# A change to a kernel

A Trainium2 kernel in raw Bass. Each change is traced through the code before it is run; then its result is given, and at the end why.

## The inputs

From the reference program:

~~~python
D_MODEL = 1024
BATCH = 1
SEQ = 256
DEPTH = 1
EPS = 1e-6
GRID_W = 64
D_MIX = D_MODEL
GLA_HEADS = 4
GLA_DK = 64
GLA_DV = 128
GLA_KEY_WIDTH = GLA_HEADS * GLA_DK
GLA_WIDTH = GLA_HEADS * GLA_DV
GLA_GATE_RANK = 16
GLA_GATE_NORM = 16.0
GLA_CHUNK = 64
ATT_HEADS = 8
ATT_KV_HEADS = 2
ATT_HEAD_DIM = 64
ATT_WIDTH = ATT_HEADS * ATT_HEAD_DIM
ATT_KV_WIDTH = ATT_KV_HEADS * ATT_HEAD_DIM
Q_BLOCK = 128
ROPE_THETA = 10000.0
N_GROUPS = 8
EXPERTS_PER_GROUP = 8
N_EXPERTS = N_GROUPS * EXPERTS_PER_GROUP
TOP_K = 2
D_EXPERT = 512
MOE_BLOCK = 128
IN_SIZES = (GLA_KEY_WIDTH, GLA_KEY_WIDTH, GLA_WIDTH, GLA_WIDTH,
            GLA_GATE_RANK, GLA_GATE_RANK,
            ATT_WIDTH, ATT_KV_WIDTH, ATT_KV_WIDTH)
D_IN = 2336
N_MEM = 256
NORM_EPS = 1e-6
NEG_INF = -1e30
MIX_WIDTH = D_MODEL
MOBA_WIDTH = MIX_WIDTH // 2
RET_WIDTH = MIX_WIDTH - MOBA_WIDTH
MOBA_HEAD_DIM = 64
MOBA_HEADS = MOBA_WIDTH // MOBA_HEAD_DIM
MOBA_BLOCK = 256
MOBA_TOPK = 3
MOBA_Q_BLOCK = 32
def setup_inputs(seed=0):
    out = dict(first_inputs(seed))
    for name, value in second_inputs(seed + 1).items():
        if name != "x":
            out[name + "_2"] = value
    return out
def setup_inputs(seed=0):
    import zlib
    import numpy as np
    out = dict(_drawn_inputs(seed))
    spreads = {}
    factors = {'gla_up_fwd_bias': 2.936,
     'gla_out_gain': 3.78,
     'q_norm_gain': 2.859,
     'k_norm_gain': 2.768,
     'b_group': 4.863,
     'b_expert': 5.897,
     'att_out_gain': 4.025,
     'norm2_gain': 2.816}
    for name, (base, spread) in spreads.items():
        noise = np.random.default_rng([zlib.crc32(name.encode()), seed]).standard_normal(out[name].shape)
        drawn = base * np.exp(spread * noise) if base else spread * noise
        out[name] = __import__('jax').numpy.asarray(drawn.astype(out[name].dtype))
    for name, factor in factors.items():
        out[name] = (out[name] * factor).astype(out[name].dtype)
    return out
~~~

## The kernel

This version passes the check below. Parts that the changes do not touch are left out, as marked.

~~~python
from contextlib import ExitStack
import numpy as np
import concourse.bass as bass
from concourse import mybir
F32 = mybir.dt.float32
I32 = mybir.dt.int32
ALU = mybir.AluOpType
ACT = mybir.ActivationFunctionType
AX = mybir.AxisListType
P = 128
SEQ, D = 256, 1024
TT = SEQ // P
KD = D // P
EPS = 1e-6
GLA_H, GLA_DK, GLA_DV, GLA_CHUNK, GLA_RANK = 4, 64, 128, 64, 16
GATE_NORM = 16.0
GQA_H, GQA_KV, HD = 8, 2, 64
NG, EPG, NE, F_EXP = 8, 8, 64, 512
D_IN = 2336
# ... lines 20 to 26 stand in the diff
POST_RING = len(POST_SLOTS)
MOBA_H, RET_H, RET_DK, RET_DV = 8, 4, 64, 128
CROSS_H, CROSS_D = 4, 256
D_FF = 2816
# ... lines 31 to 37 left out
RING, SLOT = 6, 4096
# ... lines 39 to 49 left out
MOE_UNITS = [(part, q) for q in range(BATCH) for part in ("gate", "up", "down")]
assert len(MOE_UNITS) == 2 * RING
def shape_constants():
# ... lines 53 to 83 left out
    at, n = {}, 0
    for name, a in cols.items():
        at[name] = (n, n + a.shape[1])
        n += a.shape[1]
    c1 = np.concatenate([np.asarray(a, f) for a in cols.values()], 1)
# ... lines 89 to 110 left out
def build(nc, t_in, consts, out):
    c1_at, c2_at = consts["c1_at"], consts["c2_at"]
    with ExitStack() as ctx:
        def sb(name, cols, dt=F32):
            return ctx.enter_context(nc.sbuf_tensor(name, [P, cols], dt))
        sems, counted = {}, {}
        for signal, stages in (
# ... lines 118 to 120 left out
                ("tp", "n1 mm mix n2 pm mix2 pc pf"),
                ("Ta", "n1 mm mix n2 pm mix2 pc cmix pf"),
                ("Tv", "n1 mm mix n2 pm mix2 pc cmix pf")):
            base = 0
            for group in stages.split():
                names = group.split("+")
# ... lines 127 to 134 stand in the diff
                    counted[f"{stage}_{signal}"] = ("all_" + signal, base, 1)
                    base += n
        for signal in ("sc", "nm", "exp", "scaled", "ptp", "PT", "pv"):
            for stage, base in (("gqa", 0), ("moba", 8), ("cross", 14)):
                counted[f"{stage}_{signal}"] = ("attention_" + signal, base, 1)
        for signal, name in (("gs_mm", "sc"), ("gs_tp", "ptp"), ("gs_act", "exp"), ("gs_dve", "PT")):
            counted[signal] = ("attention_" + name, 22, 1)
        for signal, base in (("gu_mm", 0), ("down_mm", 4), ("down_fin", 8)):
            counted[signal] = ("ffn_mm", base, 1)
        for signal, name, base in (("w1_second", "late_in0", 0), ("w1_third", "late_in1", 0),
# ... lines 145 to 157 stand in the diff
            if stage in ("p1", "silu11", "p7", "p5", "silu384"):
                return at("gs_act", 5 * i + 1 + ("p1", "silu11", "p7", "p5", "silu384").index(stage))
            if stage == "sums":
                return at("gs_dve", max(4 * i - 2, 1))
            return at("gs_dve", {"mult11": 4 * i + 3, "join": 4 * i + 4, "mult384": 4 * i + 5}[stage] - (i == last))
        for signal in ("moe_g", "moe_gu", "moe_d"):
            counted[signal] = (signal, 1, 1)
        def S(name):
            name = counted.get(name, (name,))[0]
            if name not in sems:
                sems[name] = ctx.enter_context(nc.semaphore(name))
            return sems[name]
        def at(name, value):
            _, base, stride = counted.get(name, (name, 0, 1))
            return S(name), base + stride * value
        ring = sb("ring", RING * SLOT)
        x = sb("x", TT * D).rearrange("p (t d) -> p t d", t=TT)
        xn = sb("xn", TT * D).rearrange("p (t d) -> p t d", t=TT)
        xT_ = sb("xT", KD * SEQ)
        xT = xT_.rearrange("p (k s) -> p k s", k=KD)
        mix_ = sb("mix", TT * D)
        mix = mix_.rearrange("p (t d) -> p t d", t=TT)
        big = sb("big", 6144)
        aux = sb("aux", 8192)
        c1 = sb("c1", consts["c1"].shape[1])
        c2 = sb("c2", KD * SEQ)
        gla_mask = aux[:, 7680:8192].bitcast(I32)
        row_gain = sb("row_gain", 2 * D).rearrange("p (r d) -> p r d", r=2)
# ... lines 186 to 188 left out
        stat = sb("stat", 128)
        rounds_i = sb("rounds_i", 1, I32)
        def C1(name, lo=0, hi=None):
            a, b = c1_at[name]
            return c1[:, a + lo:(b if hi is None else a + hi)]
        def C2(name, lo=0, hi=None):
# ... lines 195 to 197 left out
        bank = [ctx.enter_context(nc.psum_tensor(f"bank{i}", [P, 512], F32)) for i in range(8)]
# ... lines 199 to 264 left out
        proj2 = big[:, :].rearrange("p (t c) -> p t c", t=TT)
# ... lines 266 to 271 left out
        dead = c1_at["cum_f"][0]
# ... lines 273 to 278 left out
        in2_scale = stat[:, 112:114]
        mem_junk = aux[:, 1024:3072].rearrange("p (t d) -> p t d", t=TT)
        att_sq = [mix[:, 0, 0:512], mem_junk[:, 1, 0:512]]
        att_fold = [v[:, 0:P] for v in att_sq]
        att_inv = stat[:, 118:120]
# ... lines 284 to 302 stand in the diff
        ret_g = xn_flat[:, 1024:2048].rearrange("p (t c) -> p t c", t=TT)
        y = mix
        c_qT = big[:, 0:2048].rearrange("p (k s) -> p k s", k=KD)
        ffT = big[:, 0:KF * SEQ].rearrange("p (k s) -> p k s", k=KF)
        down_T = 2 * [aux[:, 3072:6144], aux[:, 0:3072]] + [aux[:, 3072:6144], aux[:, 6144:7680]]
# ... lines 308 to 362 left out
        def down_parts(n):
# ... lines 364 to 366 left out
            rows = [down_S[n][:, P * h * i:P * h * (i + 1)].rearrange("p (k s) -> p k s", k=h) for i in range(4)]
# ... lines 368 to 371 left out
        def product_bank(name, u, t):
            return 2 + u - 2 * t if name == "co" else (2 * u + t) % 4
        def post_slot(u):
            return slot(POST_SLOTS[u % POST_RING])
        def post_wait(eng, u):
            eng.wait_ge(*at(f"w2_in{u % POST_RING}", 32 * (u // POST_RING + 1)))
        block = ctx.enter_context(nc.Block())
        @block.sync
        def _(sp):
# ... lines 381 to 395 left out
            def moe_load(u, expert):
                part, _ = MOE_UNITS[u]
# ... lines 398 to 404 left out
            def moe_slot_free(u, done):
                part, q = MOE_UNITS[u - RING]
# ... lines 407 to 410 left out
            rows = chunks(t_in["w_ckv_2"][0])
# ... lines 412 to 461 left out
            for u, (src, view, signal, value) in enumerate(post):
                if u < POST_RING:
                    part, q = MOE_UNITS[RING + (POST_SLOTS[u] - G2) % RING]
# ... lines 465 to 475 left out
            for n, (t, lo, hi) in enumerate(((0, 0, D), (1, 0, 512), (1, 512, D))):
                sp.wait_ge(*at("ffn_x", n + 1))
                sp.dma_start(out_rows[:, t, lo:hi], x[:, t, lo:hi]).then_inc(S("stored"), 16)
            sp.wait_ge(*at("stored", 16 * 3))
        @block.gpsimd
        def _(pool):
# ... lines 482 to 497 left out
            def rstd(name, n, width, col, ready):
                pool.wait_ge(*at(f"{name}_ss", ready))
                pool.tensor_scalar(stat[:, col:col + n], stat[:, col:col + n], 1.0 / width, EPS, ALU.mult,
                                   ALU.add).then_inc(S("pool_chain"), 1)
                pool_chain[0] += 1
                pool.wait_ge(*at("pool_chain", pool_chain[0]))
                pool.tensor_tensor(stat[:, col:col + n], stat[:, col:col + n], C1("neghalf", 0, n),
                                   ALU.pow).then_inc(S(f"{name}_rstd"), 1)
# ... lines 506 to 515 left out
                rstd_tile("mm", t, 36)
# ... lines 517 to 543 left out
            load(row_gain[:, 0, :], t_in["g_post_mix_2"][0:1, :].to_broadcast([P, D]), "postmix_in")
            for t in range(TT):
                rstd_tile("pm", t, 38)
# ... lines 547 to 556 stand in the diff
            pool.wait_ge(*at("om_x", TT))
            load(row_gain[:, 0, :], t_in["g_post_ffn_2"][0:1, :].to_broadcast([P, D]), "postffn_in")
            for t in range(TT):
# ... lines 560 to 563 left out
            pool.tensor_tensor(stat[:, 117:118], stat[:, 114:115], stat[:, 115:116], ALU.add).then_inc(S("pool_chain"), 1)
            pool.wait_ge(*at("pool_chain", pool_chain[0] + 1))
            pool.tensor_scalar(stat[:, 117:118], stat[:, 117:118], 1.0, EPS, ALU.mult, ALU.add).then_inc(S("pool_chain"), 1)
            pool.wait_ge(*at("pool_chain", pool_chain[0] + 2))
            pool.wait_ge(*at("last_ss", 3))
            pool.tensor_tensor(stat[:, 116:117], stat[:, 116:117], stat[:, 117:118], ALU.add).then_inc(S("pool_chain"), 1)
            pool.wait_ge(*at("pool_chain", pool_chain[0] + 3))
            pool.tensor_tensor(stat[:, 57:58], stat[:, 116:117], C1("neghalf", 0, 1), ALU.pow).then_inc(S("of_rstd"), 1)
        @block.tensor
        def _(pe):
            def transposes(name, src, t, b0=None):
                if b0 is None:
                    pe.wait_ge(*at(f"{name}_n", t + 1))
                    b0 = 4 + 2 * t
                for k in range(KD):
                    i = pe.transpose(bank[b0 + k // 4][:, (k % 4) * P:(k % 4 + 1) * P],
                                     src[:, t, k * P:(k + 1) * P], ident)
                i.then_inc(S(f"{name}_tp"), 1)
# ... lines 582 to 587 left out
            def product(name, lhsT, u, t, w, n=512, third=None, rows=None):
                for k in range(KD):
                    if k == 3 and third:
                        third()
                    a = rows(k, t) if rows else lhsT[:, k, t * P:(t + 1) * P]
                    i = pe.matmul(bank[product_bank(name, u, t)][:, 0:n], a, w[:, k, :],
                                  start=(k == 0), stop=(k == KD - 1))
                i.then_inc(S(f"{name}_mm"), 1)
# ... lines 596 to 602 left out
            def linear_T(name, g, rhsT, j0=0, tiles=slice(0, SEQ), middle=None, free=None):
                w = post_slot(g).rearrange("p (k c) -> p k c", k=KD)
                lo, hi = tiles.start, tiles.stop
# ... lines 606 to 847 left out
            def gla_out(t):
# ... lines 849 to 851 left out
                for r in range(2):
# ... lines 853 to 857 left out
                    parts = [(di, ch) for di in range(2) for ch in (2 * t, 2 * t + 1)
# ... lines 859 to 1013 left out
            def unit_of(g):
                return post_slot(g).rearrange("p (k c) -> p k c", k=KD)
            def post_linear(name, T, lhsT, u, g):
                post_wait(pe, g)
                linear(name, T, lhsT, u, unit_of(g))
            def out_linear(name, T, g, next_T):
                for t in range(TT):
                    wait_T(T, t)
                    for u in range(2):
                        if t == 0:
                            post_wait(pe, g + u)
                        product(name, xT, u, t, unit_of(g + u),
                                third=(lambda: transposes(next_T, xn, 0)) if (t, u) == (1, 1) else None)
# ... lines 1027 to 1029 left out
            def in2_seven(u):
                (b11, b12, b21, b22), (t1, t2, t4) = in2_parts(u)
                s1, s2, s3, s4 = in2_S
                x00, x01, _, x11 = [gs_x[t][j] for t in range(TT) for j in range(2)]
                def block_product(b, left, right, first=True):
                    for k in range(4):
                        i = pe.matmul(in2_bank[u][b][:, 0:SEQ], left[:, k, :], right[:, k, :], start=(first and k == 0),
                                      stop=(k == 3), skip_group_check=not first)
                        if k == 3:
# ... lines 1039 to 1074 stand in the diff
                            if k == KD - 1:
                                i.then_inc(S("in2_mm"), 1)
                            yield
            in2_steps = in2_products()
# ... lines 1079 to 1084 stand in the diff
                if part == 1:
                    pe.wait_ge(*at("ck_ev", 2))
                for half in range(2):
                    for j in range(2):
# ... lines 1089 to 1091 left out
                i.then_inc(S("k_tp"), 1)
                project2(steps)
            pe.wait_ge(*at("rope", 1))
# ... lines 1095 to 1102 left out
            def moba_scores(n):
                if n >= 2:
                    pe.wait_ge(*at("moba_nm", n))
# ... lines 1106 to 1115 left out
            def moba_turn(n):
                pe.wait_ge(*at("moba_scaled", n + 1))
                if n >= 1:
                    pe.wait_ge(*at("moba_PT", n))
# ... lines 1120 to 1122 left out
            def moba_values(pair):
                pe.wait_ge(*at("moba_PT", 2 * pair + 2))
# ... lines 1125 to 1127 left out
                if pair == 1:
                    pe.wait_ge(*at("moba_o", 1))
# ... lines 1130 to 1139 left out
            def mix2_transposes(t):
                pe.wait_ge(*at("mix2_n", t + 1))
                for k in range(4):
                    i = pe.transpose(bank[4 + 2 * t + k // 2][:, (k % 2) * P:(k % 2 + 1) * P], mix[:, t, 512 + k * P:512 + (k + 1) * P], ident)
                i.then_inc(S("mix2_tp"), 1)
            def mix2_rows(k, t):
                if k < 4:
                    return moba_oT[t][:, k * P:(k + 1) * P]
                if k == 4:
                    wait_T("mix2", t)
                return xT[:, k, t * P:(t + 1) * P]
            def ret_scores(r):
                if r == 0:
                    pe.wait_ge(*at("r_T", 2))
                else:
                    pe.wait_ge(*at("ret_decayed", 2))
                for lo, hi, c in ((0, SEQ, 0), (P, SEQ, SEQ)):
                    for odd in range(2):
                        o = 64 * odd
                        i = pe.matmul(bank[6 + odd][:, c:c + hi - lo], r_kT[o:o + 64, r, c // 2:c // 2 + P], r_qT[o:o + 64, r, lo:hi],
                                      start=True, stop=True)
                        if c:
                            i.then_inc(S("ret_sc"), 1)
            pe.wait_ge(*at("m_T", 4))
            for n in range(8):
                if n < 6 and n % 2 == 0:
                    moba_scores(n)
                if n >= 3 and n % 2 == 1:
                    moba_values((n - 3) // 2)
                project2(3)
# ... lines 1170 to 1189 stand in the diff
                        c = t * P if k == 0 else SEQ
# ... lines 1191 to 1209 stand in the diff
                wait_T("pc", t)
                for u in range(2):
                    if t == 0:
                        post_wait(pe, 8 + u)
                    linear_T("cq", 8 + u, xT, 2 * u, slice(t * P, (t + 1) * P),
# ... lines 1215 to 1228 left out
            for j in range(4):
                if j % 2 == 0:
                    post_wait(pe, 12 + j // 2)
# ... lines 1232 to 1247 left out
            def gate_up_products(i):
# ... lines 1249 to 1255 left out
                post_wait(pe, 12 + GU_FIRST + i)
# ... lines 1257 to 1286 left out
            for n in range(4):
                post_wait(pe, G_DOWN + n)
                pe.wait_ge(*at("ff_h", 4 * n + 4))
                pe.wait_ge(*at("down_T", n + 1))
# ... lines 1291 to 1299 left out
            for n in (4, 5):
                post_wait(pe, G_DOWN + n)
                pe.wait_ge(*at("down_T", n + 1))
# ... lines 1303 to 1305 left out
            for part in range(2):
                down_product(4, "P4", part, part + 1)
                down_product(5, "P4", part, part + 1).then_inc(S("down_fin"), 1)
        @block.scalar
        def _(act):
            A = nc.scalar.activation
            act_chain = [0]
            def link(i):
                i.then_inc(S("act_chain"), 1)
                act_chain[0] += 1
                act.wait_ge(*at("act_chain", act_chain[0]))
# ... lines 1317 to 1323 left out
            def evac_T(name, gain=None, dst=xT, tiles=range(TT), b0=(4, 6)):
                for t in tiles:
# ... lines 1326 to 1329 left out
                    else:
                        for k in range(4):
                            i = A(dst[:, k, t * P:(t + 1) * P], src[:, k * P:(k + 1) * P], ACT.Copy,
                                  scale=col_gain[:, gain, k:k + 1])
                    i.then_inc(S(f"{name}_Ta"), 1)
# ... lines 1335 to 1340 stand in the diff
                              ).then_inc(S("colgain_in"), 16)
            act.dma_start(gain_rows[7 * KD:7 * KD + 4, :], t_in["att_out_gain"][0].rearrange("(k p) -> k p", p=P)
                          ).then_inc(S("colgain_in"), 16)
# ... lines 1344 to 1350 left out
            squares("n1", x, 0, mix, lambda t: act.wait_ge(*at(f"x_in{t}", 16)))
            act.dma_start(c1[:, P + 32:], consts["c1"][:, P + 32:]).then_inc(S("c1_rest"), 16)
            act.wait_ge(*at("n1_rstd", 1))
            def in_evac(u):
                c, n = IN_UNITS[u]
                act.wait_ge(*at("in_mm", 2 * u + 1))
                A(proj[:, 0, c:c + n], bank[0][:, 0:n], ACT.Copy, scale=stat[:, 0:1]).then_inc(S("in_ev0"), 1)
            in_evac(0)
            squares("mm", mem, 36, mem_junk, lambda t: act.wait_ge(*at(f"mem_in{t}", 16)))
# ... lines 1360 to 1425 left out
            def silu_gate(t):
                act.wait_ge(*at(f"in_ev{t}", 5))
                A(gla_sg[:, t, :], proj[:, t, C_GG:C_GG + 512], ACT.Silu).then_inc(S("gg_silu"), 1)
# ... lines 1429 to 1437 left out
            for t in range(TT):
# ... lines 1439 to 1442 left out
                A(xn[:, t, :].rearrange("p (k q) -> p q k", k=KD), x[:, t, :].rearrange("p (q k) -> p q k", k=KD), ACT.Copy,
                  scale=stat[:, 4 + t:5 + t]).then_inc(S("n2_n"), 1)
# ... lines 1445 to 1457 left out
            with act.Fori(0, rounds) as c, act.Fori(0, NB) as b:
                it = c * NB + b
                act.wait_ge(*at("moe_selT_tp", it + 1))
                A(sel_gateT, bank[5][:, 0:SEQ], ACT.Copy).then_inc(S("moe_selT"), 1)
                for q in range(BATCH):
# ... lines 1463 to 1471 left out
                    A(eg[:, q % 2, :], bank[q % 2][:, 0:P], ACT.Silu).then_inc(S("moe_e"), 1)
# ... lines 1473 to 1476 left out
                    for m in (0, 2):
                        A(y_batch[TOK * q:TOK * (q + 1), SEQ * m:SEQ * (m + 1)],
                          bank[6 + q % 2][TOK * m:TOK * (m + 1), 0:SEQ], ACT.Copy).then_inc(S("moe_y_a"), 1)
# ... lines 1480 to 1487 left out
            def evac_even(name, n, dst_of, bank_of, scale=1.0):
                for u in range(n):
                    act.wait_ge(*at(f"{name}_mm", 2 * u + 1))
                    A(dst_of(u), bank_of(u), ACT.Copy, scale=scale).then_inc(S(f"{name}_ev0"), 1)
# ... lines 1492 to 1503 stand in the diff
                act.wait_ge(*at("in2_mm", IN2_MM[u] + 1))
                if u == 0:
                    act.wait_ge(*at("in2_scale", 1))
                A(proj2[:, 0, IN2_UNITS[u]:IN2_UNITS[u] + 512], bank[0][:, :], ACT.Copy, scale=in2_scale[:, 0:1]).then_inc(S("in2_ev0"), 1)
            def moba_exp(n):
                act.wait_ge(*at("moba_nm", n + 1))
                t, heads = MOBA_GROUPS[n]
                w = (t + 1) * P
                for j, h in enumerate(heads):
                    c = MOBA_H * t + h
                    p = m_probs[:, n % 2, j * w:(j + 1) * w]
                    i = A(p, p, ACT.Exp, bias=negmax[:, c:c + 1], accum_out=esum[:, c:c + 1])
                i.then_inc(S("moba_exp"), 1)
            in2_evac(0)
            for n in range(4):
                act.wait_ge(*at("k_tp", 1 + n // 2))
# ... lines 1520 to 1549 stand in the diff
            def y_half(name, t):
                for u in range(2):
                    act.wait_ge(*at(f"{name}_mm", 2 * u + t + 1 if name == "down" else 2 * t + u + 1))
                    A(y[:, t, 512 * u:512 * (u + 1)], bank_y(name, u, t)[:, :], ACT.Copy).then_inc(S(f"{name}_ev{t}"), 1)
# ... lines 1554 to 1581 left out
            for j in range(4):
                act.wait_ge(*at("gu_mm", j + 1))
                A(ff_e[:, j % 4, :], bank[j % 4][:, 0:SEQ], ACT.Silu).then_inc(S("ff_silu"), 1)
            def gate_up_rest(i):
                quads = gate_up_buffers(i)[1]
                act.wait_ge(*gs_at("join", i))
                A(quads[:, :, 0, :], quads[:, :, 0, :], ACT.Silu).then_inc(S("gs_act"), 1)
            def gate_up_turned(i):
                j = 2 * (GU_FIRST + i)
                act.wait_ge(*at("gs_tp", i + 1))
                A(ffT[:, j:j + 2, :].rearrange("p k s -> p (k s)"), bank[7][:, :], ACT.Copy).then_inc(S("ff_h"), 2)
            act.wait_ge(*at("ff_h", 4))
            for i in range(GU_SEVEN):
# ... lines 1595 to 1598 left out
                A(p1, gate_up_bank(i, 0), ACT.Copy).then_inc(S("gs_act"), 1)
# ... lines 1600 to 1602 left out
                A(e11, gate_up_bank(i, 0)[:, 0:P], ACT.Silu).then_inc(S("gs_act"), 1)
                act.wait_ge(*at("gs_mm", 7 * i + 4))
                A(p7, gate_up_bank(i, 2), ACT.Copy).then_inc(S("gs_act"), 1)
# ... lines 1606 to 1608 left out
                A(p5, gate_up_bank(i, 3), ACT.Copy).then_inc(S("gs_act"), 1)
# ... lines 1610 to 1612 left out
            A(down_p1, DOWN_BANK["P1"][:, :], ACT.Copy).then_inc(S("down_p1"), 1)
            y_square("down", "of", 56, 0)
            for n, c in enumerate(LAST_PARTS):
                act.wait_ge(*at("down_ev1", n + 1))
                A(xn[:, 1, c], y[:, 1, c], ACT.Square, scale=D ** -0.5, accum_out=stat[:, 114 + n:115 + n]).then_inc(S("last_ss"), 1)
        @block.vector
        def _(dve):
# ... lines 1620 to 1622 left out
            def link(i):
                i.then_inc(S("dve_chain"), 1)
                dve_chain[0] += 1
                dve.wait_ge(*at("dve_chain", dve_chain[0]))
# ... lines 1627 to 1702 left out
            def gla_keys(i4):
                di, r = i4 // 2, i4 % 2
                dve.wait_ge(*at("sum_exp", 2 * di + 2))
                last = slice(63, 128, 64) if di == 0 else slice(0, 128, 64)
# ... lines 1707 to 1966 left out
            V.memset(stat[:, 121:122], 0.0).then_inc(S("moe_x"), 1)
# ... lines 1968 to 1974 left out
                        i = V.tensor_scalar(dst_of(u), bank_of(u), scale, None, ALU.mult)
                    i.then_inc(S(f"{name}_ev1"), 1)
            def two_chunks(dst, j):
# ... lines 1978 to 1990 stand in the diff
                def joined(dst, b, s, a):
                    return V.scalar_tensor_tensor(dst, in2_bank[u][b][:, 0:SEQ], s, a, ALU.mult, ALU.add)
                if part == "P6":
                    dve.wait_ge(*at("in2_mm", IN2_MM[u] + 2))
                    dve.wait_ge(*at("in2_ev0", IN2_EV[0][u] + 1))
                    joined(c12, 1, r[0], c12)
                    joined(c21, 1, r[1], c21).then_inc(S("in2_ev1"), 1)
                elif part == "P5":
                    dve.wait_ge(*at("in2_mm", IN2_MM[u] + 4))
                    dve.wait_ge(*at("in2_ev1", IN2_EV[1][u] + 1))
                    joined(c22, 2, r[1], c21).then_inc(S("in2_ev1"), 1)
                elif part == "P7":
                    dve.wait_ge(*at("in2_mm", IN2_MM[u] + 5))
                    dve.wait_ge(*at("in2_ev1", IN2_EV[1][u] + 2))
                    joined(c22, 3, r[1], c22).then_inc(S("in2_ev1"), 1)
                elif part == "P3":
                    dve.wait_ge(*at("in2_mm", IN2_MM[u] + 6))
                    joined(c12, 2, r[0], c12).then_inc(S("in2_ev1"), 1)
                else:
                    dve.wait_ge(*at("in2_mm", IN2_MM[u] + 7))
                    joined(c21, 3, r[1], c21).then_inc(S("in2_ev1"), 1)
            for t in range(TT):
                dve.wait_ge(*at("pm_Ta", t + 1))
                dve.wait_ge(*at("pm_Tv", t + 1))
            s1, s2, s3, s4 = in2_S
            V.tensor_tensor(s3, gs_x[0][0], gs_x[1][0], ALU.subtract)
# ... lines 2017 to 2023 stand in the diff
                    dve.wait_ge(*at("in2_scale", 2))
# ... lines 2025 to 2031 stand in the diff
                            .to_broadcast([P, TT, nh, hw]) for f in ("cos", "sin"))
                tmp = [rope_tmp[:, n, :, 0:nh * hw].rearrange("p t (h d) -> p t h d", d=hw) for n in range(4)]
# ... lines 2034 to 2039 stand in the diff
                t, heads = MOBA_GROUPS[n]
                w, c = (t + 1) * P, MOBA_H * t + heads[0]
                dve.wait_ge(*at("moba_sc", n + 1))
# ... lines 2043 to 2047 left out
                V.tensor_reduce(negmax[:, c:c + 2 * len(heads) - 1:2], p, AX.X, ALU.max, negate=True
                                ).then_inc(S("moba_nm"), 1)
            def moba_scale(n):
# ... lines 2051 to 2053 left out
                dve.wait_ge(*at("moba_exp", n + 1))
# ... lines 2055 to 2059 left out
            def moba_PT(n):
                dve.wait_ge(*at("moba_ptp", n + 1))
                if n >= 2:
                    dve.wait_ge(*at("moba_pv", n // 2 * 2))
                V.tensor_copy(m_probsT[n % 2], bank[4][:, :]).then_inc(S("moba_PT"), 1)
            def moba_output(t):
                dve.wait_ge(*at("moba_pv", 2 if t == 0 else 6))
                V.tensor_copy(moba_oT[t], bank[5][:, :]).then_inc(S("moba_o"), 1)
# ... lines 2068 to 2072 left out
            def ret_decay(h):
                dve.wait_ge(*at("ret_sc", h + 1))
                V.tensor_tensor(r_scores[:, h, :], bank[6 + h % 2][:, 0:W], C2("decay", h * W, (h + 1) * W), ALU.mult
# ... lines 2076 to 2092 stand in the diff
            moba_max(1)
# ... lines 2094 to 2127 stand in the diff
                                r_square[:, t, :].rearrange("p (h d) -> p h d", h=RET_H), AX.X, ALU.add).then_inc(S("ret_ss"), 1)
# ... lines 2129 to 2135 stand in the diff
                ro = ret_o[:, t, :].rearrange("p (h d) -> p h d", h=RET_H)
                link(V.tensor_tensor(ro, ro, stat[:, 40 + RET_H * t:40 + RET_H * (t + 1)].unsqueeze(2)
                                     .to_broadcast([P, RET_H, RET_DV]), ALU.mult))
                dve.wait_ge(*at("rg_silu", t + 1))
                V.tensor_tensor(mix[:, t, 512:1024], ret_o[:, t, :], ret_g[:, t, :], ALU.mult).then_inc(S("mix2_n"), 1)
# ... lines 2141 to 2149 left out
            def add_normed(of, col, signal, t, parts=1):
                dve.wait_ge(*at(f"{of}_rstd", t + 1))
                for n in range(parts):
                    c = slice(n * D // parts, (n + 1) * D // parts)
                    V.scalar_tensor_tensor(x[:, t, c], y_gained[:, c], stat[:, col + t:col + t + 1], x[:, t, c],
                                           ALU.mult, ALU.add).then_inc(S(signal), 1)
# ... lines 2156 to 2201 left out
            def down_sums(n):
# ... lines 2203 to 2208 left out
                b11, b12, b21, b22 = w[:, 0, :, 0, :], w[:, 0, :, 1, :], w[:, 1, :, 0, :], w[:, 1, :, 1, :]
# ... lines 2210 to 2212 left out
                V.tensor_tensor(t4, b21, t2, ALU.subtract).then_inc(S("down_T"), 1)
# ... lines 2214 to 2311 left out
def kernel(**inputs):
# ... lines 2313 to 2321 left out
    c1, c1_at, c2, c2_at, mask = shape_constants()
# ... lines 2323 to 2328 left out
~~~

## The check

Each version is built for the chip and then run in the instruction-level simulator with its race detector on. The run must end, and the outputs must be finite and agree with the reference within bounds. A version can fail by a data race, a semaphore race, a deadlock, NaN or inf, wrong values, a read of memory that it has not written, or a refusal by the build. The simulator fills memory that was never written with NaN and refuses most reads of bytes that still belong to an earlier tile.

## Change 1, to the kernel above

~~~diff
--- before.py
+++ after.py
@@ -20,7 +20,8 @@
 C_GQ, C_GK, C_GV, C_GG, C_Z, C_AQ, C_AK, C_AV = 0, 256, 512, 1024, 1536, 1568, 2080, 2208
 D_IN2 = 3072
 C_MQ, C_MK, C_MV, C_RQ, C_RK, C_RV, C_RG = 0, 512, 1024, 1536, 1792, 2048, 2560
-IN2_UNITS = [C_MQ, C_MK, C_MV, C_RQ, C_RV, C_RG]
+IN2_UNITS = [C_MQ, C_MK, C_MV, C_RQ, C_RG, C_RV]
+IN2_SEVEN = (1, 2, 3, 4, 5)
 MOBA_GROUPS = [(0, (0, 2, 4, 6)), (0, (1, 3, 5, 7)), (1, (0, 2)), (1, (1, 3)), (1, (4, 6)), (1, (5, 7))]
 POST_SLOTS = (2, 3, 4, 5, 0)
 POST_SCRATCH = 1
@@ -127,8 +128,11 @@
                 for i, stage in enumerate(names):
                     counted[f"{stage}_{signal}"] = ("all_" + signal, base + i + 1 - len(names), len(names))
                 base += (1 if group == "gqa" else TT) * len(names)
-        for signal, counts in (("mm", (10, 4, 22, 4, 4, 4)), ("ev0", (5, 2, 8, 2, 2, 2)),
-                               ("ev1", (5, 2, 14, 2, 2, 2))):
+        def in2_count(seven, plain):
+            return [sum(seven if v in IN2_SEVEN else plain for v in range(u)) for u in range(7)]
+        IN2_MM, IN2_EV = in2_count(7, 2), (in2_count(2, 1), in2_count(5, 1))
+        for signal, counts in (("mm", (10, 4, IN2_MM[6], 4, 4, 4)), ("ev0", (5, 2, IN2_EV[0][6], 2, 2, 2)),
+                               ("ev1", (5, 2, IN2_EV[1][6], 2, 2, 2))):
             base = 0
             for stage, n in zip("in out in2 out2 cq co".split(), counts):
                 if (stage, signal) != ("out", "ev0"):
@@ -145,13 +149,17 @@
                                    ("w2_in3", "late_in0", 16), ("w2_in4", "late_in1", 16)):
             counted[signal] = (name, base, 1)
         FIRST_QUARTERS = ("w1_first", "w1_second", "w1_third", "w1_in0")
-        counted["in2_T"], counted["down_T"] = ("down_T", 0, 1), ("down_T", 2, 1)
-        IN2_MM = (0, 2, 9, 16, 18, 20, 22)
-        IN2_EV = ((0, 1, 3, 5, 6, 7, 8), (0, 1, 6, 11, 12, 13, 14))
+        counted["in2_T"], counted["down_T"] = ("down_T", 0, 1), ("down_T", 4 * len(IN2_SEVEN), 1)
+        def in2_sum(u, part):
+            return at("in2_T", 4 * IN2_SEVEN.index(u) + 1 + ("t1", "t2", "b12", "t4").index(part))
+        def in2_joined(u, part):
+            return at("in2_ev1", IN2_EV[1][u] + 1 + ("P6", "P5", "P7", "P3", "P4").index(part))
         def in2_ready(eng, t, n):
             eng.wait_ge(*at(f"in2_ev{t}", IN2_EV[t][n]))
-            if t == 0 and n >= 2:
-                eng.wait_ge(*at("in2_ev1", IN2_EV[1][min(n, 3)]))
+            if t == 0:
+                seven = [u for u in IN2_SEVEN if u < n]
+                if seven:
+                    eng.wait_ge(*in2_joined(seven[-1], "P3"))
         counted["k_tp"], counted["att_sq"] = ("att_sum", TT, 1), ("gqa_sq", TT, 1)
         def gs_at(stage, i):
             last = GU_SEVEN - 1
@@ -284,19 +292,21 @@
         memT = c2[:, :].rearrange("p (k s) -> p k s", k=KD)
         post_scratch = slot(POST_SCRATCH)
         in2_S = [aux[:, 2048 + 512 * m:2560 + 512 * m].rearrange("p (k s) -> p k s", k=4) for m in range(4)]
-        in2_T = {1: [post_scratch[:, 1024 * m:1024 * (m + 1)] for m in range(3)],
-                 2: [mix_[:, 0:1024], mix_[:, 1024:2048], c1[:, dead:dead + D]]}
-        in2_bank = {1: bank[0:4], 2: [bank[0], bank[1], bank[6], bank[7]]}
+        in2_T = {1: [post_scratch[:, 1024 * m:1024 * (m + 1)] for m in range(3)]}
+        in2_T[2] = in2_T[4] = [mix_[:, 0:1024], mix_[:, 1024:2048], c1[:, dead:dead + D]]
+        in2_T[3] = in2_T[5] = [row_gain[:, 1, :], aux[:, 6144:7168], aux[:, 7168:8192]]
+        in2_bank = {1: bank[0:4], 5: [bank[0], bank[2], bank[1], bank[3]]}
+        in2_bank[2] = in2_bank[3] = in2_bank[4] = [bank[0], bank[1], bank[6], bank[7]]
         m_qT = post_scratch[:, 0:1024].rearrange("p (r s) -> p r s", r=4)
         m_kT = post_scratch[:, 1024:2048].rearrange("p (r s) -> p r s", r=4)
         m_probs = post_scratch[:, 2048:3072].rearrange("p (i c) -> p i c", i=2)
         m_probsT = [post_scratch[:, 3072:3584], post_scratch[:, 3584:4096]]
         moba_oT = [proj2[:, t, C_MQ:C_MQ + 512] for t in range(TT)]
-        r_qT = aux[:, 2048:2560].rearrange("p (r s) -> p r s", r=2)
-        r_kT = aux[:, 2560:3072].rearrange("p (r s) -> p r s", r=2)
+        r_qT = mix[:, 0, 0:512].rearrange("p (r s) -> p r s", r=2)
+        r_kT = mix[:, 1, 0:512].rearrange("p (r s) -> p r s", r=2)
         probs2 = aux[:, 3072:3584].rearrange("p (i c) -> p i c", i=2)
         probsT2 = aux[:, 3584:4096].rearrange("p (i c) -> p i c", i=2)
-        r_scores = aux[:, 6144:7680].rearrange("p (h c) -> p h c", h=RET_H)
+        r_scores = post_scratch[:, 0:1536].rearrange("p (h c) -> p h c", h=RET_H)
         r_square = post_scratch[:, 2048:3072].rearrange("p (t c) -> p t c", t=TT)
         rope_tmp = xn_flat.rearrange("p (n t c) -> p n t c", n=4, t=TT)
         ret_o = xn_flat[:, 0:1024].rearrange("p (t c) -> p t c", t=TT)
@@ -547,10 +557,10 @@
                 pool.wait_ge(*at("pm_rstd", t + 1))
                 pool.tensor_tensor(in2_scale[:, t:t + 1], stat[:, 38 + t:39 + t], stat[:, 6 + t:7 + t], ALU.mult
                                    ).then_inc(S("in2_scale"), 1)
-            pool.wait_ge(*at("x_final", TT))
+            for t in range(TT):
+                rstd("ret", RET_H, RET_DV, 40 + RET_H * t, t + 1)
+            pool.wait_ge(*at("in2_mm", IN2_MM[6]))
             load(row_gain[:, 1, :], t_in["g_post_cross_2"][0:1, :].to_broadcast([P, D]), "postcross_in")
-            for t in range(TT):
-                rstd("ret", RET_H, RET_DV, 40 + RET_H * t, t + 1)
             for t in range(TT):
                 rstd_tile("om", t, 48)
                 rstd_tile("pc", t, 50)
@@ -1039,36 +1049,43 @@
                             i.then_inc(S("in2_mm"), 1)
                         if k % 2 == 1:
                             yield
+                last = u - 1 in IN2_SEVEN
                 pe.wait_ge(*at("in2_ev0", IN2_EV[0][u]))
                 yield from block_product(0, x00, b11)
-                pe.wait_ge(*at("in2_ev1", 1 if u == 1 else 2))
-                pe.wait_ge(*at("in2_T", u))
+                if u == 5:
+                    pe.wait_ge(*at("moba_nm", 6))
+                else:
+                    pe.wait_ge(*(in2_joined(u - 1, "P6") if last else at("in2_ev1", IN2_EV[1][u])))
+                pe.wait_ge(*in2_sum(u, "t2"))
                 yield from block_product(1, s2, t2)
                 pe.wait_ge(*at("in2_ev0", IN2_EV[0][u] + 1))
                 yield from block_product(0, x01, b21, False)
                 if u == 2:
                     pe.wait_ge(*at("ck_ev", 4))
+                elif last:
+                    pe.wait_ge(*in2_joined(u - 1, "P3"))
                 yield from block_product(2, s1, t1)
+                pe.wait_ge(*in2_sum(u, "b12"))
+                if last and u != 2:
+                    pe.wait_ge(*in2_joined(u - 1, "P4"))
                 yield from block_product(3, s3, b12)
-                pe.wait_ge(*at("in2_ev1", IN2_EV[1][u] + 2))
+                pe.wait_ge(*in2_joined(u, "P5"))
                 yield from block_product(2, s4, b22, False)
-                pe.wait_ge(*at("in2_ev1", IN2_EV[1][u] + 3))
+                pe.wait_ge(*in2_joined(u, "P7"))
+                pe.wait_ge(*in2_sum(u, "t4"))
                 yield from block_product(3, x11, t4, False)
             def in2_products():
                 for u in range(6):
                     post_wait(pe, u)
-                    if u in in2_T:
+                    if u in IN2_SEVEN:
                         yield from in2_seven(u)
                         continue
                     w = unit_of(u)
                     for t in range(TT):
                         if u == 0:
                             wait_T("pm", t)
-                        elif u == 3:
-                            pe.wait_ge(*at("in2_ev0", IN2_EV[0][3]))
-                            pe.wait_ge(*at("in2_ev1", IN2_EV[1][2] + 1))
                         else:
-                            pe.wait_ge(*at(f"in2_ev{t}", IN2_EV[t][u]))
+                            pe.wait_ge(*(in2_joined(u - 1, "P6") if t else at("in2_ev0", IN2_EV[0][u])))
                         for k in range(KD):
                             i = pe.matmul(bank[t][:, :], xT[:, k, t * P:(t + 1) * P], w[:, k, :], start=(k == 0),
                                           stop=(k == KD - 1))
@@ -1079,6 +1096,7 @@
             def project2(n):
                 for _ in range(n):
                     next(in2_steps)
+            IN2_STEPS = 6 * 16 - 2 * len(IN2_SEVEN)
             project2(16)
             pe.wait_ge(S("moe_v_ev"), rounds * NB + 1)
             for part, steps in enumerate((11, 9)):
@@ -1170,20 +1188,34 @@
                 if 1 <= n < 7:
                     moba_turn(n - 1)
                 project2(2)
-                if n == 5:
+                if n == 6:
                     pe.wait_ge(*at("rope", 2))
+                    pe.wait_ge(*in2_joined(4, "P4"))
                     for w, c0 in enumerate((C_RQ, C_RK)):
                         for r in range(2):
                             for t in range(TT):
                                 i = pe.transpose(bank[6 + w][:, r * SEQ + t * P:r * SEQ + (t + 1) * P],
                                                  proj2[:, t, c0 + r * P:c0 + (r + 1) * P], ident)
                         i.then_inc(S("r_tp"), 1)
-                if n >= 6:
-                    ret_scores(n - 6)
+            ret_scores(0)
+            project2(IN2_STEPS - 84)
+            ret_scores(1)
             project2(4)
+            def out2_rows(t, u, lo, hi):
+                for k in range(lo, hi):
+                    if (t, u, k) == (1, 1, 5):
+                        transposes("pc", xn, 0)
+                    i = pe.matmul(bank[product_bank("out2", u, t)][:, :], mix2_rows(k, t), unit_of(6 + u)[:, k, :],
+                                  start=(k == 0), stop=(k == KD - 1))
+                if hi == KD:
+                    i.then_inc(S("out2_mm"), 1)
+            post_wait(pe, 6)
+            pe.wait_ge(*at("moba_o", 1))
+            pe.wait_ge(*at("in2_ev0", IN2_EV[0][6]))
+            out2_rows(0, 0, 0, 4)
             pe.wait_ge(*at("ret_decayed", RET_H))
             for t in range(TT):
-                in2_ready(pe, t, 5)
+                in2_ready(pe, t, 6)
             for t in range(TT):
                 for h in range(RET_H):
                     for k in range(t + 1):
@@ -1191,19 +1223,17 @@
                         i = pe.matmul(bank[6 + t][:, h * P:(h + 1) * P], r_scores[:, h, c:c + P],
                                       proj2[:, k, C_RV + h * P:C_RV + (h + 1) * P], start=(k == 0), stop=(k == t))
                 i.then_inc(S("ret_o"), 1)
-            project2(6)
+            post_wait(pe, 7)
+            out2_rows(0, 1, 0, 4)
             mix2_transposes(0)
-            project2(2)
-            for t in range(TT):
-                in2_ready(pe, t, 6)
-                pe.wait_ge(*at("moba_o", t + 1))
-                for u in range(2):
-                    if t == 0:
-                        post_wait(pe, 6 + u)
-                    if (t, u) == (0, 1):
-                        mix2_transposes(1)
-                    product("out2", xT, u, t, unit_of(6 + u), third=(lambda: transposes("pc", xn, 0)) if (t, u) == (1, 1) else None,
-                            rows=mix2_rows)
+            pe.wait_ge(*at("moba_o", 2))
+            out2_rows(1, 0, 0, 4)
+            out2_rows(0, 0, 4, KD)
+            out2_rows(0, 1, 4, KD)
+            out2_rows(1, 1, 0, 4)
+            mix2_transposes(1)
+            out2_rows(1, 0, 4, KD)
+            out2_rows(1, 1, 4, KD)
             def out2_gone(b):
                 pe.wait_ge(*at(f"out2_ev{b % 2}", b // 2 + 1))
             for t in range(TT):
@@ -1335,6 +1365,8 @@
             act.dma_start(c1[:, 0:P + 32], consts["c1"][:, 0:P + 32]).then_inc(S("c1_in"), 16)
             act.dma_start(gain_rows[0:KD, :], t_in["norm1_gain"][0].rearrange("(k p) -> k p", p=P)
                           ).then_inc(S("firstgain_in"), 16)
+            act.wait_ge(*at("clock_in", 1))
+            A(stat[:, 127:128], xn[:, 0, 0:1], ACT.Copy)
             for r, name in enumerate(("g_pre_mix_2", "g_mem_2", "g_pre_cross_2", "g_pre_ffn_2",
                                       "norm2_gain", "final_gain")):
                 act.dma_start(gain_rows[KD * (r + 1):KD * (r + 2), :], (t_in[name] if name == "final_gain" else t_in[name][0]).rearrange("(k p) -> k p", p=P)
@@ -1492,12 +1524,14 @@
             def two_chunks(dst, j):
                 return dst[:, 2 * j:2 * j + 2, :].rearrange("p k s -> p (k s)")
             squares("pm", x, 38, mix, lambda t: act.wait_ge(*at("x_final", t + 1)))
-            def in2_seven(u):
+            def in2_first(u):
                 c, r = IN2_UNITS[u], [in2_scale[:, t:t + 1] for t in range(TT)]
                 act.wait_ge(*at("in2_scale", 2))
                 act.wait_ge(*at("in2_mm", IN2_MM[u] + 1))
                 A(proj2[:, 0, c + SEQ:c + 2 * SEQ], in2_bank[u][0][:, 0:SEQ], ACT.Copy, scale=r[0])
                 A(proj2[:, 1, c:c + SEQ], in2_bank[u][0][:, 0:SEQ], ACT.Copy, scale=r[1]).then_inc(S("in2_ev0"), 1)
+            def in2_second(u):
+                c, r = IN2_UNITS[u], [in2_scale[:, t:t + 1] for t in range(TT)]
                 act.wait_ge(*at("in2_mm", IN2_MM[u] + 3))
                 A(proj2[:, 0, c:c + SEQ], in2_bank[u][0][:, 0:SEQ], ACT.Copy, scale=r[0]).then_inc(S("in2_ev0"), 1)
             def in2_evac(u):
@@ -1520,30 +1554,38 @@
                 A(c_kT[:, 2 * n:2 * n + 2, :].rearrange("p k s -> p (k s)"), bank[6 + n % 2][:, :], ACT.Copy
                   ).then_inc(S("ck_ev"), 1)
                 if n == 1:
-                    in2_seven(1)
-            in2_seven(2)
+                    in2_first(1)
+                    in2_second(1)
+            in2_first(2)
+            in2_second(2)
             for r in range(2):
                 act.wait_ge(*at("m_tp", r + 1))
                 A(two_chunks(m_qT, r), bank[2 + r][:, :], ACT.Copy, scale=HD ** -0.5).then_inc(S("m_T"), 1)
             moba_exp(0)
             moba_exp(1)
-            in2_evac(3)
-            for n in range(2, 6):
-                moba_exp(n)
-            in2_evac(4)
+            in2_first(3)
+            in2_second(3)
+            moba_exp(2)
+            moba_exp(3)
+            in2_first(4)
+            moba_exp(4)
+            in2_second(4)
+            moba_exp(5)
+            in2_first(5)
             act.wait_ge(*at("r_tp", 1))
             A(two_chunks(r_qT, 0), bank[6][:, :], ACT.Copy).then_inc(S("r_T"), 1)
-            in2_evac(5)
+            in2_second(5)
+            act.wait_ge(*at("rope", 2))
+            def gate(t):
+                in2_ready(act, t, 5)
+                A(ret_g[:, t, :], proj2[:, t, C_RG:C_RG + 512], ACT.Silu).then_inc(S("rg_silu"), 1)
+            for t in range(TT):
+                gate(t)
             for t in range(TT):
                 act.wait_ge(*at("ret_o", t + 1))
                 A(r_square[:, t, :], bank[6 + t][:, :], ACT.Square).then_inc(S("ret_sq"), 1)
                 A(ret_o[:, t, :], bank[6 + t][:, :], ACT.Copy).then_inc(S("ret_oc"), 1)
-            act.wait_ge(*at("rope", 2))
-            def gate(t):
-                in2_ready(act, t, 6)
-                A(ret_g[:, t, :], proj2[:, t, C_RG:C_RG + 512], ACT.Silu).then_inc(S("rg_silu"), 1)
-            for t in range(TT):
-                gate(t)
+            for t in range(TT):
                 act.wait_ge(*at("mix2_tp", t + 1))
                 A(xT[:, 4:6, t * P:(t + 1) * P], bank[4 + 2 * t][:, 0:2 * P].rearrange("p (k s) -> p k s", k=2), ACT.Copy
                   ).then_inc(S("mix2_Ta"), 1)
@@ -1978,13 +2020,20 @@
                 return dst[:, 2 * j:2 * j + 2, :].rearrange("p k s -> p (k s)")
             evac_T("pm", 1)
             scaled("fin", x, 6, row_gain[:, 1, :], x, "x_final")
-            def in2_sums(u):
+            def in2_sums(u, *parts):
                 (b11, b12, b21, b22), (t1, t2, t4) = in2_parts(u)
-                post_wait(dve, u)
-                link(V.tensor_tensor(t1, b12, b11, ALU.subtract))
-                link(V.tensor_tensor(t2, b22, t1, ALU.subtract))
-                V.tensor_tensor(b12, b22, b12, ALU.subtract)
-                V.tensor_tensor(t4, b21, t2, ALU.subtract).then_inc(S("in2_T"), 1)
+                for part in parts:
+                    if part == "t1":
+                        post_wait(dve, u)
+                        V.tensor_tensor(t1, b12, b11, ALU.subtract).then_inc(S("in2_T"), 1)
+                    elif part == "t2":
+                        dve.wait_ge(*in2_sum(u, "t1"))
+                        V.tensor_tensor(t2, b22, t1, ALU.subtract).then_inc(S("in2_T"), 1)
+                    elif part == "b12":
+                        V.tensor_tensor(b12, b22, b12, ALU.subtract).then_inc(S("in2_T"), 1)
+                    else:
+                        dve.wait_ge(*in2_sum(u, "t2"))
+                        V.tensor_tensor(t4, b21, t2, ALU.subtract).then_inc(S("in2_T"), 1)
             def in2_seven(u, part):
                 c, r = IN2_UNITS[u], [in2_scale[:, t:t + 1] for t in range(TT)]
                 c12, c21, c22 = proj2[:, 0, c + SEQ:c + 2 * SEQ], proj2[:, 1, c:c + SEQ], proj2[:, 1, c + SEQ:c + 2 * SEQ]
@@ -2017,7 +2066,7 @@
             link(V.tensor_tensor(s1, gs_x[1][0], gs_x[1][1], ALU.add))
             link(V.tensor_tensor(s2, s1, gs_x[0][0], ALU.subtract))
             V.tensor_tensor(s4, gs_x[0][1], s2, ALU.subtract)
-            in2_sums(1)
+            in2_sums(1, "t1", "t2", "b12", "t4")
             def in2_evac(u):
                 dve.wait_ge(*at("in2_mm", IN2_MM[u] + 2))
                 if u == 0:
@@ -2025,7 +2074,7 @@
                 V.tensor_scalar(proj2[:, 1, IN2_UNITS[u]:IN2_UNITS[u] + 512], bank[1][:, :], in2_scale[:, 1:2], None, ALU.mult
                                 ).then_inc(S("in2_ev1"), 1)
             dve.wait_ge(*at("c2_in", 16))
-            def rope(c0, nh, hw, name):
+            def rope(c0, nh, hw, name, between=None):
                 v = proj2[:, :, c0:c0 + nh * HD].rearrange("p t (h d) -> p t h d", d=HD)
                 lo, hi = v[:, :, :, 0:hw], v[:, :, :, hw:2 * hw]
                 cos, sin = (C2(f"{name}_{f}").rearrange("p (t d) -> p t d", t=TT).unsqueeze(2)
@@ -2034,6 +2083,8 @@
                 for n, (a, b) in enumerate(((lo, cos), (hi, sin), (hi, cos), (lo, sin))):
                     i = V.tensor_tensor(tmp[n], a, b, ALU.mult)
                 link(i)
+                if between:
+                    between()
                 link(V.tensor_tensor(lo, tmp[0], tmp[1], ALU.subtract))
                 V.tensor_tensor(hi, tmp[2], tmp[3], ALU.add).then_inc(S("rope"), 1)
             def moba_max(n):
@@ -2076,17 +2127,24 @@
                                 ).then_inc(S("ret_decayed"), 1)
             in2_evac(0)
             dve.wait_ge(*at("pm_ss", TT))
-            in2_sums(2)
-            for part in ("P6", "P5", "P7", "P3", "P4"):
+            in2_sums(2, "t1", "t2", "b12", "t4")
+            in2_seven(1, "P6")
+            in2_sums(3, "t1")
+            for part in ("P5", "P7", "P3"):
                 in2_seven(1, part)
+            dve.wait_ge(*at("k_tp", 2))
+            in2_sums(3, "t2")
+            in2_seven(1, "P4")
             for t in range(TT):
                 in2_ready(dve, t, 2)
             rope(C_MQ, 2 * MOBA_H, 8, "moba")
             in2_seven(2, "P6")
+            in2_sums(3, "b12")
             for r in range(2):
                 dve.wait_ge(*at("m_tp", 3 + r))
                 V.tensor_copy(two_chunks(m_kT, r), bank[4 + r][:, :]).then_inc(S("m_T"), 1)
             in2_seven(2, "P5")
+            in2_sums(3, "t4")
             in2_seven(2, "P7")
             moba_max(0)
             in2_seven(2, "P3")
@@ -2094,34 +2152,53 @@
             in2_seven(2, "P4")
             moba_scale(0)
             moba_scale(1)
+            in2_seven(3, "P6")
             moba_PT(0)
+            in2_sums(4, "t1")
             moba_max(2)
+            in2_sums(4, "t2")
+            in2_seven(3, "P5")
             moba_PT(1)
             moba_max(3)
             moba_scale(2)
+            in2_seven(3, "P7")
             moba_output(0)
+            in2_seven(3, "P3")
+            in2_sums(4, "b12")
+            in2_seven(3, "P4")
             moba_PT(2)
-            in2_evac(3)
+            in2_sums(4, "t4")
             moba_scale(3)
             moba_max(4)
+            in2_seven(4, "P6")
             moba_PT(3)
             moba_max(5)
             moba_scale(4)
-            dve.wait_ge(*at("rope", 1))
-            for t in range(TT):
-                in2_ready(dve, t, 4)
-            rope(C_RQ, 2 * RET_H, 32, "ret")
+            in2_seven(4, "P5")
+            in2_sums(5, "t1")
+            in2_seven(4, "P7")
+            in2_sums(5, "t2")
             moba_PT(4)
             moba_scale(5)
+            dve.wait_ge(*at("rope", 1))
+            for t in range(TT):
+                in2_ready(dve, t, 4)
+            rope(C_RQ, 2 * RET_H, 32, "ret", lambda: in2_seven(4, "P3"))
+            in2_seven(4, "P4")
+            moba_PT(5)
+            in2_sums(5, "b12", "t4")
             dve.wait_ge(*at("r_tp", 2))
             V.tensor_copy(two_chunks(r_kT, 0), bank[7][:, :]).then_inc(S("r_T"), 1)
-            moba_PT(5)
+            in2_seven(5, "P6")
+            in2_seven(5, "P5")
             ret_decay(0)
             ret_decay(1)
-            in2_evac(4)
+            in2_seven(5, "P7")
             moba_output(1)
+            in2_seven(5, "P3")
             ret_decay(2)
             ret_decay(3)
+            in2_seven(5, "P4")
             for t in range(TT):
                 dve.wait_ge(*at("ret_sq", t + 1))
                 V.tensor_reduce(stat[:, 40 + RET_H * t:40 + RET_H * (t + 1)],
@@ -2129,7 +2206,6 @@
             for t in range(TT):
                 if t == 1:
                     mix2_evac(0)
-                    in2_evac(5)
                 dve.wait_ge(*at("ret_oc", t + 1))
                 dve.wait_ge(*at("ret_ss", t + 1))
                 dve.wait_ge(*at("ret_rstd", t + 1))
~~~

### Trace

1. The hunks in order.
 - Constants: `IN2_UNITS` swaps RG and RV; `IN2_SEVEN = (1,2,3,4,5)`.
 - Counts: `IN2_MM`, `IN2_EV` are computed; `down_T` base is 20; `in2_sum`, `in2_joined` are new, and the body of `in2_ready` changes.
 - Buffers: units 3 and 5 use `row_gain[:,1,:]` and `aux[6144:8192]`; unit 4 reuses unit 2's; unit 5 uses banks 0,2,1,3. `r_qT`, `r_kT` move to `mix`, `r_scores` to `post_scratch[0:1536]`.
 - Pool: ret rstd comes before the `row_gain[:,1]` load, which waits for all of `in2_mm`.
 - PE: finer waits, five seven-product units, r transposes at n=6, out2 in half rows.
 - ACT: `clock_in` wait and a copy into `stat[:,127]`; split evacuations; gate before the ret squares.
 - DVE: sums split in four increments and interleaved, `between` in `rope`.

2. Counts. `in2_count(7,2)` gives 0,2,9,16,23,30,37. ev0 gives 0,1,3,5,7,9,11, and ev1 gives 0,1,6,11,16,21,26. PE increments once per block (7 per unit), ACT twice, DVE five times. The stage totals use entry [6], so the following bases match. `in2_T` runs 1..20, and down starts at 20 with five units × 4. DVE order of sums: all of 1, all of 2, 3 t1,t2,b12,t4, then the same for 4 and 5. P-parts per unit are always P6,P5,P7,P3,P4, with no unit overtaking another. The indices match, and DVE alone increments both.

3. Generator steps. Unit 0 yields 16; a seven unit yields 7×2=14; total 86 = `IN2_STEPS`. Old total: 4×16+2×14=92. Old visible calls: 16+20+40+4+6+2=88, so the omitted lines 1095-1102 take 4. New: 16+20+4+40+2+4=86. `next` never exhausts. Unit bases are 16,30,44,58,72.

4. Sum hazards: can b12 be overwritten while t1 still reads it? `dve.wait_ge(*in2_sum(u, "t1"))` precedes t2, and b12 follows t2. t4 waits for t2. PE waits t2 before block 1; by then t1, used by block 2, is done too. It waits b12 before block 3 and t4 before the last. Closed.

5. Buffer reuse. Unit 4 t1 and t2 go into `mix_`; unit 2 reads end at its seventh product, and `in2_seven(2, "P4")` waits for that before `in2_sums(4,"t1")`. Unit 5 t1 is issued after `in2_seven(3,"P4")`. Unit 3 t1 overwrites `row_gain[:,1]`, last read by `scaled("fin", ...)` earlier on the same DVE queue, with completed waits between. The Pool reload waits for 37 products. `aux[6144:8192]` is first written after `dve.wait_ge(*at("k_tp", 2))`; its old owner is omitted, but that wait matches the transposes emptying it.

6. Bank reuse. Units 2, 3, 4 share 0,1,6,7. For unit 3: bank 0 waits `IN2_EV[0][3]`=5, bank 1 waits P6 of 2, bank 6 waits P3, bank 7 waits P4. Each is the last read of that bank. Unit 5: bank 2 (block 1) and bank 3 (block 3) held moba scores; `moba_nm` 6 follows their last maximum. Bank 1 was unit 4's P6 bank, covered by waiting P3. Bank 0 waits ev0=9. The skill's PSUM page asks for separation by bank and quadrant; these waits give it. Within a unit, block 2 again waits P5 and block 3 again waits P7 before adding.

7. r transposes at n=6. Steps reach 43+5n then 45+5n: at n=6 73 and 75, unit 4 having ended at 72. Banks 6,7 wait P4 of 4. `r_qT`=mix_[0:512] and `r_kT`=mix_[1024:1536] overlap unit 4's t1 and t2, but `r_tp` implies all its products are finished. `r_scores` overlaps `m_qT`, `m_kT`; `ret_sc` is issued by PE after all moba scores. Closed.

8. Does the interleaving deadlock? First trips: step 33 wants P6 of 1 and t2 of 2; both come from DVE before k_tp. P3 of 1 needs step 28, after k_tp 2, with no DVE item ahead needing more. Step 35 wants ev0=4, from ACT after ck_ev 4. `rope` 1 needs P4 of 1, step 30. Closed.

9. Middle trips. n=2: step 55 wants P5 of 3; DVE first passes `moba_max(2)` (scores at n=2 start) and needs step 52, issued in that trip. n=3: step 57 wants P7 of 3, behind `moba_scale(2)`; ACT reaches exp(2) after `in2_second(3)`, step 50. n=4: step 63 wants ev0=8, from `in2_first(4)`, step 60, after exp(3), nm 4. n=5: step 69 wants P5 of 4, behind `moba_scale(4)`; exp(4) follows `in2_first(4)`. All are supplied.

10. Last trips. n=6: step 71 wants P7 of 4 (step 68) and t4. `moba_turn(5)` wants scaled 6, which DVE gives before `rope`; exp(5) follows `in2_second(4)`, step 64. The rope's inner P3 needs step 70, from n=5. Step 75 wants t2 of 5, already issued. P4 of 4 needs step 72, done. n=7: steps 76-80; `ret_scores(0)` wants r_T 2. DVE's copy comes after PT(5) and the sums, and ACT's after first(5), step 74. P5 of 5 needs step 80, issued. `ret_scores(1)` wants decayed 2, ahead of P7. Steps 83 and 85 want P5 and P7 of 5; P7 needs step 82, and P3 needs step 84. No cycle.

11. Readers of proj2. `gate` uses RG, unit 4: `in2_ready(act,t,5)` wants ev0 9 and P3 of 4, or ev1 21. V is unit 5: ready 6 wants 11 and P3, or 26. The ret rope reads unit 3: ready 4. `ret_g` overwrites `rope_tmp` after `rope` 2. Matches.

12. out2. `out2_rows(0,0,0,4)` uses bank 0 after ev0=11, `moba_oT[0]` after `moba_o` 1. Banks 2,1,3 follow `in2_ready(pe,t,6)`. `mix2_transposes(0)` writes bank 5, still read by `moba_output(1)`? `mix2_n` is issued by DVE after it. The final increments keep order (0,0),(0,1),(1,0),(1,1).

13. out2_mm 2 now comes before `mix2_transposes(1)`. Could ACT write `y` (= `mix`) or junk in `xn` under `mix[:,1]` or `ret_o[:,1]` reads? ACT first finishes the loop waiting `mix2_tp` 2, which needs `mix2_n` 2. The `pc` transposes at k=5 want pc_n for t=0, needing out2_mm 2 and `mix2_tp` 2, both issued earlier on PE. Closed.

14. Pool: `rstd("ret")` needs only ret_ss, and its in2_mm wait is then already met. The load's former wait for x_final is implied, since the in2 products wait for `in2_T` sums that DVE issues after `scaled("fin", ...)`.

15. ACT `clock_in`: its increment and the first write of `xn[:,0,0:1]` are not printed; nothing in the diff adds them, so an existing clock warm-up must supply them. Later xn writers follow n1_rstd, which follows this copy on the ACT queue. The SP table's release values (in 308-362) are also omitted; `IN2_MM` existed before and remains the natural source.

16. Weighing: no printed line yields a fault. The riskiest new access is unit 5's block 1 in bank 2, closed by `pe.wait_ge(*at("moba_nm", 6))`; next is unit 3's use of `aux[6144:8192]`, closed by `k_tp` 2. The remaining risk sits in the unprinted `clock_in` and release values. The forecast is a pass.

Verdict before the run: it passes the check (chance of passing: 84 in 100).

### Result

The version passed the check. It also gave the right result on a Trainium2 chip.

## Why change 1 passed

A near version deadlocked:

~~~text
DeadlockException: Deadlock detected!
simulate(): machine quiescent with 45 timeline(s) still parked — deadlock:
  core 0 I-1966: parked on SemWait { wait: SyncWait { sync_type: semaphore, id: 197, ant_name: Some("attention_PT"), wait_mode: sem_ge_imm, wait_value: Some(14), wait_reg: None }, receive_overhead_ns: 29 }
  core 0 I-297: parked on SemWait { wait: SyncWait { sync_type: semaphore, id: 110, ant_name: Some("all_mm"), wait_mode: sem_ge_imm, wait_value: Some(51), wait_reg: None }, receive_overhead_ns: 0 }
[cut]
~~~

From that version to this one:

~~~diff
--- before.py
+++ after.py
@@ -1217,6 +1217,4 @@
             for t in range(TT):
                 in2_ready(pe, t, 6)
-                if t == 0:
-                    continue
             for t in range(TT):
                 for h in range(RET_H):
@@ -2188,9 +2186,9 @@
             rope(C_RQ, 2 * RET_H, 32, "ret", lambda: in2_seven(4, "P3"))
             in2_seven(4, "P4")
+            moba_PT(5)
             in2_sums(5, "b12", "t4")
             dve.wait_ge(*at("r_tp", 2))
             V.tensor_copy(two_chunks(r_kT, 0), bank[7][:, :]).then_inc(S("r_T"), 1)
             in2_seven(5, "P6")
-            moba_PT(5)
             in2_seven(5, "P5")
             ret_decay(0)
~~~

The tightest place is the DVE order around `moba_PT(5)`. At n=7 the PE runs `moba_values(2)` before `project2(3)`, and that waits for `moba_PT` 6. With base 8 this is `attention_PT` 14, the value in the message.

The PE has then issued in2 steps up to 75. `in2_seven(5, "P6")` needs unit 5's second product, which increments at step 76 (base 72, four half-blocks). Step 76 lies behind that PE wait.

In the near version `moba_PT(5)` stood after `in2_seven(5, "P6")`: DVE waited for step 76 and the PE waited for `moba_PT` 6. That cycle holds on every schedule.

Here `moba_PT(5)` follows `in2_seven(4, "P4")`, which needs step 72, issued at n=6. Its own `moba_ptp` 6 comes from `moba_turn(5)` in the same trip, and `moba_pv` 4 from the values at n=5. So the sixth `moba_PT` increment arrives before n=7 needs it.

DVE's own wait would be `all_mm` 14+30+2 = 46, in the part cut off. The printed 51 is 14+37, all in2 products, likely a downstream waiter. The rule, in-order queues with the needed increment behind a wait, comes from the code and the message.

The trace in hindsight. The forecast was right. Steps 8 to 10 decided it by walking the trips, and their step numbers recount correctly. The gap is in step 10: at n=7 it lists "steps 76-80" without testing that `moba_values(2)` waits for `moba_PT` 6 first, the very wait that parked in the near version. It notes only that the r_kT copy "comes after PT(5) and the sums". Step 15 rested on left-out lines for `clock_in` and the SP release values, and step 5 on the omitted old owner of `aux[6144:8192]`. The passing run shows that none of these failed.

To carry over. When DVE work is interleaved with a PE stream, check for each DVE wait on a PE product that every DVE increment the PE needs before issuing that product stands earlier in the DVE order, including waits at the head of the last loop trips.
